# A change to a kernel

A Trainium2 kernel in raw Bass. Each change is traced through the code before it is run; then its result is given, and at the end why.

## The inputs

From the reference program:

~~~python
D_MODEL = 1024
BATCH = 1
SEQ = 1024
DEPTH = 1
CTX_LEN = 256
GRID_W = 64
N_MOD = 9
EPS = 1e-6
D_FF = 2816
ATTN_HEADS = 8
ATTN_KV_HEADS = 2
HEAD_DIM = 64
ROPE_AXIS_DIM = HEAD_DIM // 2
ROPE_THETA = 10000.0
BLOCK_Q = 128
GLA_HEADS = 4
GLA_DK = 64
GLA_DV = 128
GLA_RANK = 16
GLA_GATE_NORM = 16.0
GLA_CHUNK = 64
ATTN_Q_W = ATTN_HEADS * HEAD_DIM
ATTN_KV_W = ATTN_KV_HEADS * HEAD_DIM
GLA_K_W = GLA_HEADS * GLA_DK
GLA_V_W = GLA_HEADS * GLA_DV
N_BRANCH = 2
IN_SIZES = (ATTN_Q_W, ATTN_KV_W, ATTN_KV_W, GLA_K_W, GLA_K_W, GLA_V_W, GLA_V_W, 2 * GLA_RANK, N_BRANCH * D_MODEL)
IN_SPLITS = tuple(int(v) for v in np.cumsum(IN_SIZES)[:-1])
IN_WIDTH = int(sum(IN_SIZES))
kernel_name = "hybrid_gqa_gla_macaron_dit_layer"
_drawn_inputs = setup_inputs
def setup_inputs(seed: int = 0) -> dict:
    key = jax.random.key(seed)
    ks = jax.random.split(key, 19)
    def nrm(k, shape, scale):
        return jax.random.normal(k, shape, jnp.float32) * scale
    D = D_MODEL
    return {
        "x": nrm(ks[0], (BATCH, SEQ, D), 1.0),
        "c": nrm(ks[1], (BATCH, D), 1.0),
        "ctx": nrm(ks[2], (BATCH, CTX_LEN, D), 1.0),
        "c_ctx": nrm(ks[3], (D,), 1.0),
        "w_mod": nrm(ks[4], (DEPTH, D, N_MOD * D), 0.5 * D ** -0.5),
        "b_mod": nrm(ks[5], (DEPTH, N_MOD * D), 0.02),
        "g_norm": 1.0 + nrm(ks[6], (DEPTH, 3, D), 0.02),
        "w_ffn_up": nrm(ks[7], (DEPTH, 2, D, 2 * D_FF), D ** -0.5),
        "w_ffn_down": nrm(ks[8], (DEPTH, 2, D_FF, D), D_FF ** -0.5),
        "w_in": nrm(ks[9], (DEPTH, D, IN_WIDTH), D ** -0.5),
        "g_q": 1.0 + nrm(ks[10], (DEPTH, HEAD_DIM), 0.02),
        "g_k": 1.0 + nrm(ks[11], (DEPTH, HEAD_DIM), 0.02),
        "w_decay": nrm(ks[12], (DEPTH, 2, GLA_RANK, GLA_K_W), GLA_RANK ** -0.5),
        "b_decay": nrm(ks[13], (DEPTH, 2, GLA_K_W), 0.1),
        "g_gla": 1.0 + nrm(ks[14], (DEPTH, GLA_DV), 0.02),
        "w_branch": nrm(ks[15], (DEPTH, N_BRANCH, ATTN_Q_W, D), ATTN_Q_W ** -0.5),
        "b_gate": nrm(ks[16], (DEPTH, N_BRANCH * D), 0.1),
        "w_out": nrm(ks[17], (DEPTH, D, D), D ** -0.5),
        "g_final": 1.0 + nrm(ks[18], (D,), 0.02),
    }
def setup_inputs(seed=0):
    import zlib
    import numpy as np
    out = dict(_drawn_inputs(seed))
    spreads = {}
    factors = {'ctx': 5.422,
     'c_ctx': 4.585,
     'b_mod': 3.422,
     'g_norm': 8.0,
     'g_q': 8.0,
     'g_k': 8.0,
     'w_decay': 2.808,
     'b_decay': 8.0,
     'g_gla': 8.0,
     'b_gate': 8.0,
     'g_final': 2.904}
    for name, (base, spread) in spreads.items():
        noise = np.random.default_rng([zlib.crc32(name.encode()), seed]).standard_normal(out[name].shape)
        drawn = base * np.exp(spread * noise) if base else spread * noise
        out[name] = __import__('jax').numpy.asarray(drawn.astype(out[name].dtype))
    for name, factor in factors.items():
        out[name] = (out[name] * factor).astype(out[name].dtype)
    return out
~~~

## The kernel

This version passes the check below. Parts that the changes do not touch are left out, as marked.

~~~python
from contextlib import ExitStack
import concourse.bass as bass
from concourse import mybir
import numpy as np
F32 = mybir.dt.float32
F32R = mybir.dt.float32r
I32 = mybir.dt.int32
ALU = mybir.AluOpType
ACT = mybir.ActivationFunctionType
AX_X = mybir.AxisListType.X
P = 128
D = 1024
KT = D // P
SEQ = 1024
CTX = 256
TOK = SEQ + CTX
D_FF = 2816
EPS = 1e-6
HEADS, KV_HEADS, HD = 8, 2, 64
GLA_HEADS, DK, DV = 4, 64, 128
RANK = 16
GATE_NORM = 16.0
GRID_W = 64
ROPE_THETA = 10000.0
SCALE = HD ** -0.5
LAT = [(0, 512), (512, 512)]
ALL = LAT + [(1024, 256)]
C_Q, C_K, C_V = 0, 512, 640
C_GQ, C_GK, C_GV, C_GZ, C_LOW, C_GATE = 768, 1024, 1280, 1792, 2304, 2336
A_BMOD, A_GNORM, A_GFINAL, A_BGATE, A_C = 0, 72, 96, 104, 120
B_CCTX, B_BDEC, B_GGLA, B_GQ, B_GK = 0, 8, 12, 13, 14
B_ROWS = 15
N_LEVELS = 7
K_ID, K_ONES, K_BLK, K_PERM, K_MASK = 0, 1, 2, 3, 4
N_CONST = K_MASK + N_LEVELS
PANEL0 = 2
CHUNK = 128
N_CHUNKS = TOK // CHUNK
LAT_CHUNKS = SEQ // CHUNK
# ... lines 40 to 52 left out
def rope_tables():
    axis = HD // 2
    freqs = np.float32(ROPE_THETA) ** (-np.arange(0, axis, 2, dtype=np.float32) / np.float32(axis))
    t = np.arange(SEQ)
    row, col = (t // GRID_W).astype(np.float32), (t % GRID_W).astype(np.float32)
    ang = np.concatenate([row[:, None] * freqs, col[:, None] * freqs], axis=-1).astype(np.float32)
    d = np.arange(P)
    sign = np.where(d % HD < HD // 2, -1, 1).astype(np.float32)
    cos, sin = np.cos(ang).T, np.sin(ang).T
    return np.stack([cos[d % axis], sin[d % axis] * sign[:, None]]).astype(np.float32)
def build(nc, x, c, ctx_in, c_ctx, w_mod, b_mod, g_norm, w_ffn_up, w_ffn_down, w_in, g_q, g_k,
# ... lines 64 to 66 left out
    def at(name, kb, shape, dt=F32):
        return nc.alloc_sbuf_tensor_at(name, [P, *shape], dt, offset=base + int(kb * 1024))
    def sem(name):
        return stack.enter_context(nc.semaphore(name))
# ... lines 71 to 101 left out
    psum = stack.enter_context(nc.psum_tensor("psum", [P, 8 * 512], F32))
# ... lines 103 to 121 left out
    def split_panel(dve, p, n=1024):
        q, par = p
        dve.wait_ge(raw_loaded[par], 16 * q)
        dve.wait_ge(panel_used, 2 * q + par - 1)
        nc.vector.tensor_copy(wh[:, par, 0:n], raw[:, par, 0:n]).then_inc(panel_split, 1)
        dve.wait_ge(panel_split, 4 * q + 2 * par + 1)
        nc.vector.tensor_tensor(wl[:, par, 0:n], raw[:, par, 0:n], wh[:, par, 0:n].bitcast(F32),
                                ALU.subtract).then_inc(panel_split, 1)
    def pn(p):
        return (p // 2, p % 2)
    def load_panel(sp, p, dst, src):
        q, par = p
        sp.wait_ge(panel_split, 4 * q + 2 * par - 2)
        sp.dma_start(dst, src).then_inc(raw_loaded[par], 16)
    def wait_panel(pe, p):
        q, par = p
        pe.wait_ge(panel_split, 4 * q + 2 * par + 2)
    def three(pe, o, hi_w, lo_w, hi_x, lo_x, first, last):
        pe.matmul(o, hi_w, hi_x, start=first, stop=False)
        pe.matmul(o, hi_w, lo_x, start=False, stop=False)
        return pe.matmul(o, lo_w, hi_x, start=False, stop=last)
    MOD_BLOCKS = 9 * D // 512
    MOD_GROUP = MOD_BLOCKS // 3
    MOD_LATE = 4 * MOD_GROUP
    def mod_slot(p):
        return (mod_raw if p < MOD_LATE else mod_raw_late)[p % 3]
    def mod_load(sp, p):
        n, half = p // 2, p % 2
        if p >= 3:
            sp.wait_ge(mod_product, p - 2)
        src = w_mod[0].rearrange("(k p) n -> p k n", p=P)[:, 4 * half:4 * half + 4, n * 512:(n + 1) * 512]
        sp.dma_start(mod_slot(p)[:, :, :], src).then_inc(mod_loaded[p % 3], 16)
    def load_sp(sp):
        rows = lambda a: a.rearrange("(r c) -> r c", c=P)
        vec = [
            (vec_a[A_BMOD:A_BMOD + 72, :], rows(b_mod[0])),
            (vec_a[A_GNORM:A_GNORM + 24, :], g_norm[0].rearrange("i (r c) -> (i r) c", c=P)),
            (vec_a[A_GFINAL:A_GFINAL + 8, :], rows(g_final)),
            (vec_a[A_BGATE:A_BGATE + 16, :], rows(b_gate[0])),
            (vec_a[A_C:A_C + 8, :], rows(c[0])),
            (vec_b[B_CCTX:B_CCTX + 8, :], rows(c_ctx)),
            (vec_b[B_BDEC:B_BDEC + 4, :], b_decay[0].rearrange("i (r c) -> (i r) c", c=P)),
            (vec_b[B_GGLA:B_GGLA + 1, :], g_gla),
            (vec_b[B_GQ:B_GQ + 1, 0:HD], g_q), (vec_b[B_GQ:B_GQ + 1, HD:P], g_q),
            (vec_b[B_GK:B_GK + 1, 0:HD], g_k), (vec_b[B_GK:B_GK + 1, HD:P], g_k),
        ]
        sp.dma_start(cst[:, :, :], consts.rearrange("p (n c) -> p n c", c=P)).then_inc(const_loaded, 16)
        for dst, src in vec:
            sp.dma_start(dst, src).then_inc(vec_loaded, 16)
        for i in range(TOK // P):
            src = x[0, i * P:(i + 1) * P, :] if i < SEQ // P else ctx_in[0, i * P - SEQ:(i + 1) * P - SEQ, :]
            sp.dma_start(x_rows[:, i, :], src).then_inc(rows_loaded[i], 16)
        for p in range(MOD_LATE):
            mod_load(sp, p)
    N_VEC_DMA = 12
    def load_pe(pe):
        pe.wait_ge(const_loaded, 16)
        pe.wait_ge(vec_loaded, 16 * N_VEC_DMA)
        pe.transpose(ps[7][:, 0:P], vec_a[:, :], ident).then_inc(cols_ready, 1)
        pe.transpose(ps[7][:, P:P + B_ROWS], vec_b[0:B_ROWS, :], ident[0:B_ROWS, 0:B_ROWS]).then_inc(cols_ready, 1)
        for i in range(TOK // P):
            pe.wait_ge(rows_loaded[i], 16)
            for q in range(2):
                u = 2 * i + q
                if u >= 6:
                    pe.wait_ge(turn_evac_s if q else turn_evac_v, (u - 6) // 2 + 1)
                for k in range(4):
                    mm = pe.transpose(ps[u % 6][:, k * P:(k + 1) * P],
                                      x_rows[:, i, (4 * q + k) * P:(4 * q + k + 1) * P], ident)
                mm.then_inc(turned, 1)
        pe.wait_ge(silu_c_done, 2)
        pe.wait_ge(cols_copied, 3)
        pe.wait_ge(turn_evac_v, 10)
        pe.wait_ge(turn_evac_s, 10)
    def mod_pe(pe, blocks, to_turn):
        def turn(n):
            pe.wait_ge(mod_copied, n + 1)
            for q in range(4):
                m = 4 * (n % MOD_GROUP) + q
                mm = pe.transpose(ps[3 + n // MOD_GROUP][:, 2 * m:2 * m + 2],
                                  mod_row[0:2, n % 2, q * P:(q + 1) * P], ident[0:2, 0:2])
            mm.then_inc(mod_turned, 1)
        for n in blocks:
            if n >= 2:
                pe.wait_ge(mod_copied, n - 1)
            for half in range(2):
                p = 2 * n + half
                pe.wait_ge(mod_loaded[p % 3], 16 * (p // 3 + 1))
                for k in range(4):
                    mm = pe.matmul(ps[6 + n % 2][0:2, :], silu_c[:, 4 * half + k, :], mod_slot(p)[:, k, :],
                                   start=(p % 2 == 0 and k == 0), stop=(p % 2 == 1 and k == 3))
                mm.then_inc(mod_product, 1)
            if n - 2 in to_turn:
                turn(n - 2)
        for n in blocks[-2:]:
            if n in to_turn:
                turn(n)
    def mod_copy(dve, n):
        dve.wait_ge(mod_product, 2 * (n + 1))
        if n >= 2:
            dve.wait_ge(mod_turned, n - 1)
        nc.vector.tensor_copy(mod_row[0:2, n % 2, :], ps[6 + n % 2][0:2, :]).then_inc(mod_copied, 1)
    def mod_finish(dve, i):
        dve.wait_ge(mod_turned, MOD_GROUP * (i + 1))
        nc.vector.tensor_tensor(modv[:, 24 * i:24 * i + 24, :],
                                ps[3 + i][:, 0:48].rearrange("p (n s) -> p n s", s=2),
                                cols_a[:, A_BMOD + 24 * i:A_BMOD + 24 * i + 24].unsqueeze(2)
                                .to_broadcast([P, 24, 2]), ALU.add).then_inc(mod_evac, 1)
        dve.wait_ge(mod_evac, i + 1)
        nc.vector.scalar_tensor_tensor(
            coef[:, i, :, :], modv[:, 8 * (3 * i + 1):8 * (3 * i + 2), :], 1.0,
            cols_a[:, A_GNORM + 8 * i:A_GNORM + 8 * i + 8].unsqueeze(2).to_broadcast([P, 8, 2]),
            ALU.add, ALU.mult).then_inc(coef_done, 1)
        nc.vector.tensor_scalar(gates[:, i, :, :], modv[:, 8 * (3 * i + 2):8 * (3 * i + 3), :],
                                1.0 if i == 1 else 0.5, None, ALU.mult).then_inc(coef_done, 1)
    def turn_evac(nc_copy, q, done):
        for i in range(TOK // P):
            u = 2 * i + q
            nc_copy(u, h0[:, 4 * q:4 * q + 4, i * P:(i + 1) * P],
                    ps[u % 6][:, :].rearrange("p (k t) -> p k t", k=4)).then_inc(done, 1)
    def load_act(act):
        act.wait_ge(cols_copied, 3)
        nc.scalar.activation(silu_c[:, :, 0], cols_a[:, A_C:A_C + 8], ACT.Silu).then_inc(silu_c_done, 1)
        nc.scalar.activation(silu_c[:, :, 1], cols_b[:, B_CCTX:B_CCTX + 8], ACT.Silu).then_inc(silu_c_done, 1)
        def copy(u, o, i):
            act.wait_ge(turned, u + 1)
            return nc.scalar.activation(o, i, ACT.Copy)
        turn_evac(copy, 1, turn_evac_s)
    def load_dve(dve):
        nc.vector.memset(eps, EPS).then_inc(cols_copied, 1)
        dve.wait_ge(cols_ready, 2)
        nc.vector.tensor_copy(cols_a[:, :], ps[7][:, 0:P]).then_inc(cols_copied, 1)
        nc.vector.tensor_copy(cols_b[:, 0:B_ROWS], ps[7][:, P:P + B_ROWS]).then_inc(cols_copied, 1)
        def copy(u, o, i):
            dve.wait_ge(turned, u + 1)
            return nc.vector.tensor_copy(o, i)
        turn_evac(copy, 0, turn_evac_v)
        dve.wait_ge(cols_copied, 3)
    class Norm:
        sq_done, sq_used = sem("sq_done"), sem("sq_used")
        root_done, rstd_done = sem("root_done"), sem("rstd_done")
        scaled, hi_done, lo_done = sem("scaled"), sem("hi_done"), sem("lo_done")
        total_done = sem("total_done")
        def __init__(self, c0, i, h, hi, lo, chunks, final=None):
            self.i, self.h, self.hi, self.lo, self.chunks, self.final = i, h, hi, lo, chunks, final
            self.c0, self.u0 = c0, KT * c0
        def normed(self, eng, c):
            eng.wait_ge(self.lo_done, self.u0 + KT * (c + 1))
        def act(self, act, ready, early=False):
            C = len(self.chunks)
            def square(c, k):
                t0, w = self.chunks[c]
                u = c * KT + k
                ready(act, c, k)
                if u >= 2:
                    act.wait_ge(self.sq_used, self.u0 + u - 1)
                nc.scalar.activation(sq[:, u % 2, 0:w], self.h[:, k, t0:t0 + w], ACT.Square)\
                    .then_inc(self.sq_done, 1)
            def root(c):
                t0, w = self.chunks[c]
                if early:
                    act.wait_ge(self.total_done, c + 1)
                else:
                    act.wait_ge(self.sq_used, self.u0 + KT * (c + 1))
                nc.scalar.activation(rstd[:, t0:t0 + w], ps[c][:, 0:w], ACT.Sqrt, bias=eps, scale=1.0 / D)\
                    .then_inc(self.root_done, 1)
            def high(c, k):
                t0, w = self.chunks[c]
                s = 1 if t0 >= SEQ else 0
                u = c * KT + k
                act.wait_ge(self.scaled, self.u0 + u + 1)
                nc.scalar.activation(self.hi[:, k, t0:t0 + w], norm_t[:, u % 2, 0:w], ACT.Identity,
                                     bias=modv[:, 8 * 3 * self.i + k, s:s + 1]).then_inc(self.hi_done, 1)
            if early:
                for c in range(C):
                    for k in range(KT):
                        square(c, k)
                    root(c)
            else:
                for k in range(KT):
                    square(0, k)
            for c in range(C):
                if not early:
                    root(c)
                for k in range(KT):
                    if self.final is None:
                        high(c, k)
                    if c + 1 < C and not early:
                        square(c + 1, k)
        def pe(self, pe):
            for c, (t0, w) in enumerate(self.chunks):
                for k in range(KT):
                    u = c * KT + k
                    pe.wait_ge(self.sq_done, self.u0 + u + 1)
                    pe.matmul(ps[c][:, 0:w], ones, sq[:, u % 2, 0:w], start=(k == 0), stop=(k == KT - 1))\
                        .then_inc(self.sq_used, 1)
        def early_sums(self, dve):
            for c, (t0, w) in enumerate(self.chunks):
                acc = sq_sum[:, c % 2, 0:w]
                for k in range(KT):
                    u = c * KT + k
                    dve.wait_ge(self.sq_done, u + 1)
                    if k == 0:
                        if c >= 2:
                            dve.wait_ge(self.total_done, c - 1)
                        nc.vector.tensor_copy(acc, sq[:, u % 2, 0:w]).then_inc(self.sq_used, 1)
                    else:
                        dve.wait_ge(self.sq_used, u)
                        nc.vector.tensor_tensor(acc, acc, sq[:, u % 2, 0:w], ALU.add).then_inc(self.sq_used, 1)
        def early_pe(self, pe):
            for c, (t0, w) in enumerate(self.chunks):
                pe.wait_ge(self.sq_used, KT * (c + 1))
                pe.matmul(ps[c][:, 0:w], ones, sq_sum[:, c % 2, 0:w], start=True, stop=True)\
                    .then_inc(self.total_done, 1)
        def inverse(self, dve, c):
            t0, w = self.chunks[c]
            dve.wait_ge(self.root_done, self.c0 + c + 1)
            nc.vector.reciprocal(rstd[:, t0:t0 + w], rstd[:, t0:t0 + w]).then_inc(self.rstd_done, 1)
        def dve(self, dve, after=lambda u: None, early=False):
            n = len(self.chunks)
            if self.final is None:
                dve.wait_ge(coef_done, 2 * (self.i + 1))
            def lo(u):
                c, k = divmod(u, KT)
                t0, w = self.chunks[c]
                s = 1 if t0 >= SEQ else 0
                dve.wait_ge(self.hi_done, self.u0 + u + 1)
                nc.vector.scalar_tensor_tensor(self.lo[:, k, t0:t0 + w], norm_t[:, u % 2, 0:w],
                                               modv[:, 8 * 3 * self.i + k, s:s + 1],
                                               self.hi[:, k, t0:t0 + w].bitcast(F32), ALU.add, ALU.subtract)\
                    .then_inc(self.lo_done, 1)
            for c, (t0, w) in enumerate(self.chunks):
                if not early:
                    self.inverse(dve, c)
                dve.wait_ge(self.rstd_done, self.c0 + c + 1)
                for k in range(KT):
                    u = c * KT + k
                    if self.final is not None:
                        nc.vector.scalar_tensor_tensor(self.final[:, k, t0:t0 + w], self.h[:, k, t0:t0 + w],
                                                       cols_a[:, A_GFINAL + k:A_GFINAL + k + 1],
                                                       rstd[:, t0:t0 + w], ALU.mult, ALU.mult)\
                            .then_inc(self.scaled, 1)
                        continue
                    s = 1 if t0 >= SEQ else 0
                    if u >= 2:
                        dve.wait_ge(self.lo_done, self.u0 + u - 1)
                    nc.vector.scalar_tensor_tensor(norm_t[:, u % 2, 0:w], self.h[:, k, t0:t0 + w],
                                                   coef[:, self.i, k, s:s + 1], rstd[:, t0:t0 + w],
                                                   ALU.mult, ALU.mult).then_inc(self.scaled, 1)
                    if u >= 1:
                        lo(u - 1)
                    after(u)
            if self.final is None:
                lo(n * KT - 1)
    class Ffn:
        GROUPS = D_FF // 256
        def __init__(self, tag, f, gate_i, h, norm, hid_hi, hid_lo, chunks, panel0):
            self.f, self.gate_i, self.h, self.norm = f, gate_i, h, norm
            self.hh, self.hl, self.chunks, self.panel0 = hid_hi, hid_lo, chunks, panel0
            self.up_done = sem(f"up_done_{tag}")
            self.a_free = sem(f"a_free_{tag}")
            self.b_free = sem(f"b_free_{tag}")
            self.hid_done = sem(f"hid_done_{tag}")
            self.down_done = sem(f"down_done_{tag}")
            self.down_free = sem(f"down_free_{tag}")
            self.end_panel = panel0 + 6 * self.GROUPS
            self.down_banks = (6, 7, 5) if len(chunks) == 3 else (6, 7, 2, 5)
            self.n_down = len(self.down_banks)
        def run(self, eng, body):
            with eng.Fori(0, self.GROUPS - 1) as g:
                body(g, False)
            body(self.GROUPS - 1, True)
        def panel(self, g, j):
            return (3 * g + (self.panel0 + j) // 2, (self.panel0 + j) % 2)
        def slot(self, j):
            return (self.panel0 + j) % 2
        def sp(self, sp):
            up = w_ffn_up[0, self.f].rearrange("(k p) n -> p k n", p=P)
            down = w_ffn_down[0, self.f].rearrange("(k p) n -> p k n", p=P)
            def body(g, last):
                for j in range(4):
                    col = g * 256 + (j // 2) * P + (j % 2) * D_FF
                    load_panel(sp, self.panel(g, j), raw[:, self.slot(j), :].rearrange("p (k n) -> p k n", k=KT),
                               up[:, :, bass.ds(col, P)])
                for j in range(4, 6):
                    load_panel(sp, self.panel(g, j), raw[:, self.slot(j), :].rearrange("p (k n) -> p k n", k=2),
                               down[:, bass.ds(g * 2, 2), (j - 4) * 512:(j - 3) * 512])
            self.run(sp, body)
        def pe(self, pe):
            C = len(self.chunks)
            def body(g, last):
                for j in range(4):
                    t, half = j // 2, j % 2
                    wait_panel(pe, self.panel(g, j))
                    for c, (t0, w) in enumerate(self.chunks):
                        if j == 0:
                            self.norm.normed(pe, c)
                        pe.wait_ge(self.b_free if half else self.a_free, g * (2 * C) + (t * C + c + 1))
                        if j == 1 and c == 2:
                            pe.wait_ge(self.down_free, g * (8 * C) + self.n_down)
                        o = ps[c + 3 * half][:, 0:w]
                        for k in range(KT):
                            mm = three(pe, o, wh[:, self.slot(j), k * P:(k + 1) * P],
                                       wl[:, self.slot(j), k * P:(k + 1) * P],
                                       self.norm.hi[:, k, t0:t0 + w], self.norm.lo[:, k, t0:t0 + w],
                                       k == 0, k == KT - 1)
                        mm.then_inc(self.up_done if c < C - 1 else panel_used, 1)
                for j in range(4, 6):
                    wait_panel(pe, self.panel(g, j))
                    for n in range(4):
                        for c, (t0, w) in enumerate(self.chunks):
                            i = ((j - 4) * 4 + n) * C + c
                            if j == 4 and n == 0:
                                pe.wait_ge(self.hid_done, g * (4 * C) + 2 * (C + c) + 2)
                            pe.wait_ge(self.down_free, g * (8 * C) + (i + 1))
                            o = ps[self.down_banks[i % self.n_down]][:, 0:w]
                            for k in range(2):
                                cols = slice(k * 512 + n * P, k * 512 + (n + 1) * P)
                                mm = three(pe, o, wh[:, self.slot(j), cols], wl[:, self.slot(j), cols],
                                           self.hh[:, k, t0:t0 + w], self.hl[:, k, t0:t0 + w], k == 0, k == 1)
                            mm.then_inc(self.down_done if not (n == 3 and c == C - 1) else panel_used, 1)
            self.run(pe, body)
        def wait_up(self, eng, g, t, half, c):
            C = len(self.chunks)
            if c < C - 1:
                eng.wait_ge(self.up_done, g * (4 * (C - 1)) + ((2 * t + half) * (C - 1) + c + 1))
            else:
                eng.wait_ge(panel_used, g * 6 + (self.panel0 + 2 * t + half + 1))
        def act(self, act):
            C = len(self.chunks)
            act.sem_inc(self.a_free, C)
            def body(g, last):
                for t in range(2):
                    for c, (t0, w) in enumerate(self.chunks):
                        self.wait_up(act, g, t, 0, c)
                        act.wait_ge(self.b_free, g * (2 * C) + (t * C + c + 1))
                        nc.scalar.activation(silu_a[:, c, 0:w], ps[c][:, 0:w], ACT.Silu).then_inc(self.a_free, 1)
            self.run(act, body)
        def dve(self, dve):
            C = len(self.chunks)
            dve.sem_inc(self.b_free, C)
            dve.sem_inc(self.down_free, self.n_down)
            def hidden(g, t):
                for c, (t0, w) in enumerate(self.chunks):
                    u = t * C + c
                    self.wait_up(dve, g, t, 1, c)
                    dve.wait_ge(self.a_free, g * (2 * C) + (u + C + 1))
                    nc.vector.tensor_tensor(prod[:, c % 2, 0:w], silu_a[:, c, 0:w], ps[3 + c][:, 0:w],
                                            ALU.mult).then_inc(self.b_free, 1)
                    dve.wait_ge(self.b_free, g * (2 * C) + (u + C + 1))
                    nc.vector.tensor_copy(self.hh[:, t, t0:t0 + w], prod[:, c % 2, 0:w]).then_inc(self.hid_done, 1)
                    dve.wait_ge(self.hid_done, g * (4 * C) + (2 * u + 1))
                    nc.vector.tensor_tensor(self.hl[:, t, t0:t0 + w], prod[:, c % 2, 0:w],
                                            self.hh[:, t, t0:t0 + w].bitcast(F32), ALU.subtract)\
                        .then_inc(self.hid_done, 1)
            def residual(g, j, ns):
                for n in ns:
                    for c, (t0, w) in enumerate(self.chunks):
                        i = ((j - 4) * 4 + n) * C + c
                        if n == 3 and c == C - 1:
                            dve.wait_ge(panel_used, g * 6 + (self.panel0 + j + 1))
                        else:
                            dve.wait_ge(self.down_done, g * (8 * C - 2) + (i - (j - 4) + 1))
                        s = 1 if t0 >= SEQ else 0
                        k = (j - 4) * 4 + n
                        hk = self.h[:, k, t0:t0 + w]
                        nc.vector.scalar_tensor_tensor(hk, ps[self.down_banks[i % self.n_down]][:, 0:w], gates[:, self.gate_i, k, s:s + 1],
                                                       hk, ALU.mult, ALU.add).then_inc(self.down_free, 1)
            def body(g, last):
                for j in range(6):
                    if j < 4:
                        split_panel(dve, self.panel(g, j + 1))
                    if j in (1, 3):
                        hidden(g, j // 2)
                    if j == 4:
                        dve.wait_ge(self.down_free, g * (8 * C) + self.n_down)
                    if j >= 4:
                        residual(g, j, (0,))
                        if not (last and j == 5):
                            split_panel(dve, self.panel(g, j + 1))
                        residual(g, j, (1, 2, 3))
            self.run(dve, body)
        def wait_end(self, eng):
            eng.wait_ge(self.down_free, self.n_down + 8 * len(self.chunks) * self.GROUPS)
    def result_pe(pe, ready):
        for i in range(SEQ // P):
            ready(pe, i)
            for q in range(2):
                u = 2 * i + q
                if u >= 6:
                    pe.wait_ge(fin_evac_s if q else fin_evac_v, (u - 6) // 2 + 1)
                for k in range(4):
                    mm = pe.transpose(ps[2 + u % 6][:, k * P:(k + 1) * P],
                                      y_fin[:, 4 * q + k, i * P:(i + 1) * P], ident)
                mm.then_inc(fin_turned, 1)
    def result_copy(eng, q, copy, done):
        for i in range(SEQ // P):
            u = 2 * i + q
            eng.wait_ge(fin_turned, u + 1)
            copy(y_rows[:, i, q * 512:(q + 1) * 512], ps[2 + u % 6][:, :]).then_inc(done, 1)
    def result_sp(sp):
        for i in range(SEQ // P):
            sp.wait_ge(fin_evac_v, i + 1)
            sp.wait_ge(fin_evac_s, i + 1)
            sp.dma_start(out[0, i * P:(i + 1) * P, :], y_rows[:, i, :]).then_inc(out_stored[i % 2], 16)
        for b in range(2):
            sp.wait_ge(out_stored[b], 16 * (SEQ // P // 2))
# ... lines 529 to 574 left out
    h_dram = nc.dram_tensor("h_saved", (P, KT, SEQ), F32, kind="Internal").ap()
    gate_dram = nc.dram_tensor("gates_saved", (20, P, SEQ), F32, kind="Internal").ap()
    win = [(C_K, P, ALL, lambda t0, w: k_f[:, t0:t0 + w]), (C_V, P, ALL, lambda t0, w: v_f[:, t0:t0 + w])]
    win += [(C_GK + i * P, P, ALL, lambda t0, w, i=i: gk_f[:, i, t0:t0 + w]) for i in range(2)]
    win += [(C_GV + i * P, P, ALL, lambda t0, w, i=i: gv_f[:, i, t0:t0 + w]) for i in range(4)]
    win += [(C_LOW, 2 * RANK, ALL, lambda t0, w: low_f[0:2 * RANK, t0:t0 + w])]
    win += [(C_Q + i * P, P, LAT, lambda t0, w, i=i: q_f[:, i, t0:t0 + w]) for i in range(4)]
    win += [(C_GQ + i * P, P, LAT, lambda t0, w, i=i: gq_f[:, i, t0:t0 + w]) for i in range(2)]
    N_KEPT = len(win)
    win += [(C_GZ + i * P, P, LAT, i) for i in range(4)]
# ... lines 585 to 589 left out
    def win_sp(sp, panel0, ffn0, norm):
        w = w_in[0].rearrange("(k p) n -> p k n", p=P)
        for i, (col, width, _, _) in enumerate(win):
            p = panel0 + i
            load_panel(sp, pn(p), raw[:, p % 2, 0:KT * width].rearrange("p (k n) -> p k n", k=KT),
                       w[:, :, col:col + width])
            if i == 0:
                ffn0.wait_end(sp)
                sp.dma_start(h_dram, h0[:, :, 0:SEQ]).then_inc(h_saved, 16)
# ... lines 599 to 640 left out
    def win_dve(dve, panel0):
        for i, (_, width, _, _) in enumerate(win):
            if i >= 1:
                split_panel(dve, pn(panel0 + i), KT * width)
# ... lines 645 to 653 left out
    def gla_setup_sp(sp):
        sp.wait_ge(panel_split, 2 * merge_p0)
        mod_load(sp, MOD_LATE)
        mod_load(sp, MOD_LATE + 1)
        sp.wait_ge(dec_zero, 1)
        sp.dma_start(wdec[0:RANK, 0:256], w_decay[0, 0]).then_inc(dec_loaded, 16)
        sp.dma_start(wdec[RANK:2 * RANK, 256:512], w_decay[0, 1]).then_inc(dec_loaded, 16)
        for n in range(4):
            sp.wait_ge(saved[n], 16 * 10)
        for p in range(MOD_LATE + 2, 2 * MOD_BLOCKS):
            mod_load(sp, p)
# ... lines 665 to 672 left out
    def gla_state_pe(pe, n_win_units):
# ... lines 674 to 681 left out
        for u, (j, c) in enumerate(dec_units):
            t0, w = ALL[c]
            if u >= 2:
                pe.wait_ge(g_min, u - 1)
            pe.matmul(ps[u % 2][:, 0:w], wdec[0:2 * RANK, j * P:(j + 1) * P], low_f[0:2 * RANK, t0:t0 + w],
                      start=True, stop=True).then_inc(g_logit, 1)
        def turn_keys(s):
            d, ch, _, _ = steps[s]
            if s >= 2:
                pe.wait_ge(g_kcopy, s - 1)
            for t in range(2):
                mm = pe.transpose(ps[s % 2][:, t * P:(t + 1) * P], kk[:, 2 * d + t, ch * P:(ch + 1) * P], ident)
            mm.then_inc(g_kt, 1)
        pe.wait_ge(g_vcopy, N_CHUNKS)
        mod_pe(pe, range(2 * MOD_GROUP, MOD_BLOCKS), range(2 * MOD_GROUP, MOD_BLOCKS))
        pe.wait_ge(g_kk, 4)
        turn_keys(0)
# ... lines 699 to 711 left out
    def gla_state_act(act):
# ... lines 713 to 715 left out
        for u, (j, c) in enumerate(dec_units):
            t0, w = ALL[c]
            b = cols_b[:, B_BDEC + j:B_BDEC + j + 1]
            act.wait_ge(g_logit, u + 1)
# ... lines 720 to 737 left out
    def gla_state_dve(dve):
        nc.vector.memset(wdec[0:2 * RANK, :], 0.0).then_inc(dec_zero, 1)
        for u, (j, c) in enumerate(dec_units):
            t0, w = ALL[c]
            b = cols_b[:, B_BDEC + j:B_BDEC + j + 1]
            dve.wait_ge(g_abs, u + 1)
# ... lines 744 to 746 left out
        for j in range(4):
# ... lines 748 to 750 left out
            for ch in range(N_CHUNKS):
# ... lines 752 to 756 left out
                nc.vector.tensor_tensor_scan(o, ones, i, 0.0, ALU.mult, ALU.add).then_inc(g_scan, 1)
            mod_copy(dve, 2 * MOD_GROUP + j)
        dve.wait_ge(g_scan, 4 * N_CHUNKS)
        for j in range(4):
# ... lines 761 to 763 left out
        def decayed_keys(j):
            dve.wait_ge(g_dexp, j + 1)
            nc.vector.tensor_tensor(kk[:, j, :], dexp[:, j % 2, :], gk_f[:, j % 2, :], ALU.mult).then_inc(g_kk, 1)
# ... lines 767 to 775 left out
        decayed_keys(3)
        for n in range(2 * MOD_GROUP + 4, MOD_BLOCKS):
            mod_copy(dve, n)
        mod_finish(dve, 2)
        dve.wait_ge(g_elast, 1)
# ... lines 781 to 799 left out
    N_SCORES = N_LEVELS + 1
    def bank_of(par, cc):
        return 2 * (cc // 2) + par
    def gla_intra_pe(pe):
        for hf in range(2):
            for lv in range(N_SCORES):
                g = hf * N_SCORES + lv
                pe.wait_ge(g_qk, 2 * g + 2)
                if g >= 2:
                    pe.wait_ge(g_pred, 4 * (g - 1))
                if lv == 1 and hf > 0:
                    pe.wait_ge(g_oc, 4 * hf)
                if g == 0:
# ... lines 813 to 854 left out
        def outputs(hf):
            dve.wait_ge(g_oz, hf + 1)
            for cp in range(2):
                for par in range(2):
                    src = ps[4 + 2 * cp + par][:, :].rearrange("p (c t i) -> p t c i", c=2, t=2)
                    dst = gla_o[:, par::2, hf * 512 + cp * 256:hf * 512 + cp * 256 + 256]\
                        .rearrange("p t (c i) -> p t c i", c=2)
                    nc.vector.tensor_copy(dst, src).then_inc(g_oc, 1)
# ... lines 863 to 874 left out
                def halves(a):
                    v = a.rearrange("p t (n r s) -> p t n r s", r=2, s=s)
                    return v[:, :, :, 0, :], v[:, :, :, 1, :]
# ... lines 878 to 888 left out
            def products(lv):
                g = hf * N_LEVELS + lv - 1
                dve.wait_ge(g_eq, 2 * g + 2)
                if lv >= 2 or hf > 0:
                    dve.wait_ge(g_sc, hf * N_SCORES + lv - 1)
                nc.vector.scalar_tensor_tensor(qcs[lv % 2][:, :, :], gq_f[:, :, tok], DK ** -0.5,
                                               eqs[lv % 2][:, :, :], ALU.mult, ALU.mult).then_inc(g_qk, 1)
                nc.vector.tensor_tensor(kcs[lv % 2][:, :, :], gk_f[:, :, tok], eks[lv % 2][:, :, :], ALU.mult)\
                    .then_inc(g_qk, 1)
# ... lines 898 to 930 left out
    def gla_out_sp(sp):
        for n in range(4):
            sp.wait_ge(saved[n], 16 * 10)
        sp.wait_ge(g_oz, 2)
        sp.dma_start(gz_s[:, :, :], gate_dram[0:4].rearrange("n p t -> p n t")).then_inc(z_loaded, 16)
    def gla_out_act(act):
        def square(u):
            hd, c = o_units[u]
            if u >= 2:
                act.wait_ge(o_ss, u - 1)
            nc.scalar.activation(sq[:, u % 2, :], gla_o[:, hd, c * 512:(c + 1) * 512], ACT.Square).then_inc(o_sq, 1)
# ... lines 942 to 952 left out
    def gla_out_pe(pe):
        for u in range(8):
            pe.wait_ge(o_sq, u + 1)
            if u >= 4:
                pe.wait_ge(o_ln, u - 3)
            pe.matmul(ps[u % 4][:, :], ones, sq[:, u % 2, :], start=True, stop=True).then_inc(o_ss, 1)
# ... lines 959 to 974 left out
    qk_copies = [4 if kind == "k" else 2 for kind, _, _ in qk_units]
    qk_blocks = [(4 * c if kind == "k" else 10 + 8 * t + 4 * c, 4 * c if kind == "k" else 8 * t + 4 * c, ALL[c][1] // P)
                 for kind, t, c in qk_units]
    rope_loaded, k_sq, k_ss, k_root, k_inv, k_spread, k_r_done, k_norm, k_perm, k_a, k_b, k_rot, k_hi, k_lo = (
# ... lines 979 to 981 left out
    def qk_src(unit):
        kind, t, c = unit
        t0, w = ALL[c]
        if kind == "k":
            return k_f[:, t0:t0 + w], t0, w
        return q_f[:, t, t0:t0 + w], t0, w
    def qk_sp(sp):
        sp.dma_start(rope_t[:, :, :], rope.rearrange("a p t -> p a t")).then_inc(rope_loaded, 16)
    def qk_act(act):
        def square(u):
            src, _, w = qk_src(qk_units[u])
            if u >= 2:
                act.wait_ge(k_ss, u - 1)
            nc.scalar.activation(qk_sq[:, u % 2, 0:w], src, ACT.Square).then_inc(k_sq, 1)
# ... lines 996 to 1005 left out
        for u, (kind, t, c) in enumerate(qk_units):
            t0, w = ALL[c]
            act.wait_ge(k_rot, u + 1)
            for half in range(2):
# ... lines 1010 to 1057 left out
    def qk_dve(dve):
# ... lines 1059 to 1069 left out
        def low(u):
            kind, t, c = qk_units[u]
            t0, w = ALL[c]
            dve.wait_ge(k_hi, sum(qk_copies[:u + 1]))
            for half in range(2):
# ... lines 1075 to 1112 left out
    N_K_LO = sum(qk_copies)
# ... lines 1114 to 1117 left out
    Q_BLOCKS = SEQ // P
    N_STEP = HEADS * Q_BLOCKS
    N_PAIR = N_STEP // 2
    TGROUPS = [(0, 4), (4, 8), (8, 10)]
    TG = len(TGROUPS)
    K_TILES = TOK // P
    def latent_scores(i):
        return psum[:, SEQ * (i % 2):SEQ * (i % 2 + 1)]
    context_scores = ps[4][:, 0:CTX]
    def turned_of(i, r):
        a, b = TGROUPS[r]
        return ps[5 + (TG * i + r) % 2][:, 0:(b - a) * P]
    def att_pe(pe):
        pe.wait_ge(k_lo, N_K_LO)
        pe.wait_ge(v_lo, 3)
        def score(i, context):
            hd, qt = divmod(i, Q_BLOCKS)
            kv = hd // (HEADS // KV_HEADS)
            if context and i >= 1:
                pe.wait_ge(exp_ctx, i)
            if not context and i >= 2:
                pe.wait_ge(exp_lat, i - 1)
            for t0, w in ALL[2:] if context else LAT:
                o = context_scores if context else latent_scores(i)[:, t0:t0 + w]
                q = qs[:, hd, qt * P:(qt + 1) * P]
# ... lines 1143 to 1145 left out
        def turn(i, groups):
            pe.wait_ge(exp_lat, i + 1)
            pe.wait_ge(dg_done, i + 1)
            for r in groups:
                a, b = TGROUPS[r]
                n = TG * i + r
                if n >= 2:
                    pe.wait_ge(p_lo, n - 1)
                for kt in range(a, b):
                    mm = pe.matmul(turned_of(i, r)[:, (kt - a) * P:(kt - a + 1) * P],
                                   probs[i % 3][:, kt * P:(kt + 1) * P], diag[:, i % 2, :], start=True, stop=True)
                mm.then_inc(t_done, 1)
        def values(v, tiles):
            kv = 2 * v // Q_BLOCKS // (HEADS // KV_HEADS)
            pe.wait_ge(p_lo, 2 * TG * (v + 1))
            if v >= 1:
                pe.wait_ge(os_done, v)
            o = ps[7][:, 0:256]
            for kt in tiles:
                w = vv[:, kt, kv, :, :].rearrange("p a d -> p (a d)")
                pe.matmul(o, w, pth[:, v % 2, kt, :], start=(kt == 0), stop=False)
                mm = pe.matmul(o, w, ptl[:, v % 2, kt, :], start=False, stop=(kt == K_TILES - 1))
            if K_TILES - 1 in tiles:
                mm.then_inc(pv_done, 1)
# ... lines 1170 to 1183 left out
    def att_act(act):
        def exp_context(i):
            act.wait_ge(nm_done, i + 1)
            if i >= 3:
                act.wait_ge(t_done, TG * (i - 2))
            nc.scalar.activation(probs[i % 3][:, SEQ:TOK], context_scores, ACT.Exp, bias=nmax[:, i:i + 1],
                                 scale=SCALE, accum_out=rs[:, i, 1:2]).then_inc(exp_ctx, 1)
        def exp_latent(i):
            nc.scalar.activation(probs[i % 3][:, 0:SEQ], latent_scores(i), ACT.Exp, bias=nmax[:, i:i + 1],
                                 scale=SCALE, accum_out=rs[:, i, 0:1]).then_inc(exp_lat, 1)
        def high(i, groups):
            v = i // 2
            if v >= 2:
                act.wait_ge(pv_done, v - 1)
            for r in groups:
                a, b = TGROUPS[r]
                act.wait_ge(t_done, TG * i + r + 1)
                nc.scalar.activation(pth[:, v % 2, a:b, (i % 2) * P:(i % 2 + 1) * P],
                                     turned_of(i, r).rearrange("p (k q) -> p k q", q=P), ACT.Copy).then_inc(p_hi, 1)
        def fold(v):
            act.wait_ge(pv_done, v + 1)
            if v >= 2:
                act.wait_ge(os_done, v - 1)
            nc.scalar.activation(att_t[0:HD, 0, v % 2, :], ps[7][HD:P, 0:256], ACT.Copy)\
                .then_inc(ot_done, 1)
        for i in range(N_STEP + 4):
# ... lines 1210 to 1213 left out
            if i < N_STEP:
                exp_latent(i)
            if i >= 5 and i % 2 == 1:
                fold((i - 5) // 2)
            if 1 <= i <= N_STEP:
                high(i - 1, (0, 1))
    def att_dve(dve):
        def maxima(i):
            dve.wait_ge(s_lat, i + 1)
            nc.vector.reduce_max(mtot[:, i, 0:1], latent_scores(i), AX_X).then_inc(mx_done, 1)
            dve.wait_ge(s_ctx, i + 1)
            nc.vector.reduce_max(mtot[:, i, 1:2], context_scores, AX_X).then_inc(mx_done, 1)
        def bias(i):
            dve.wait_ge(mx_done, 2 * (i + 1))
            nc.vector.tensor_scalar(nmax[:, i:i + 1], mtot[:, i, 0:1], mtot[:, i, 1:2], -SCALE, ALU.max, ALU.mult)\
                .then_inc(nm_done, 1)
        def low(i, r):
            v = i // 2
            a, b = TGROUPS[r]
            q = slice((i % 2) * P, (i % 2 + 1) * P)
            dve.wait_ge(p_hi, TG * i + r + 1)
            nc.vector.tensor_tensor(ptl[:, v % 2, a:b, q], turned_of(i, r).rearrange("p (k q) -> p k q", q=P),
                                    pth[:, v % 2, a:b, q].bitcast(F32), ALU.subtract).then_inc(p_lo, 1)
        def total(i):
            dve.wait_ge(exp_ctx, i + 1)
            dve.wait_ge(exp_lat, i + 1)
            nc.vector.tensor_tensor(rtot[:, i:i + 1], rs[:, i, 0:1], rs[:, i, 1:2], ALU.add).then_inc(rt_done, 1)
        def inverse(i):
            dve.wait_ge(rt_done, i + 1)
            nc.vector.reciprocal(rinv[:, i:i + 1], rtot[:, i:i + 1]).then_inc(ri_done, 1)
        def diagonal(i):
            dve.wait_ge(ri_done, i + 1)
            if i >= 2:
                dve.wait_ge(t_done, TG * (i - 1))
            nc.vector.tensor_scalar(diag[:, i % 2, :], ident, rinv[:, i:i + 1], None, ALU.mult).then_inc(dg_done, 1)
# ... lines 1249 to 1263 left out
        for i in range(N_STEP + 5):
# ... lines 1265 to 1271 left out
            if before:
                inverse(i - 1)
            for r in range(TG):
                if 2 <= i < N_STEP + 2:
                    low(i - 2, r)
                if r == 0 and before:
                    diagonal(i - 1)
                if i >= 6 and i % 2 == 0:
                    finish((i - 6) // 2, r)
    gate_loaded = [sem("gate_loaded0"), sem("gate_loaded1")]
# ... lines 1282 to 1331 left out
    def merge_dve(dve, panel0):
# ... lines 1333 to 1356 left out
        for n in range(KT):
# ... lines 1358 to 1361 left out
                dve.wait_ge(h_back, 16)
            for c, (t0, w) in enumerate(LAT):
                if c == 0:
                    dve.wait_ge(w_done, n + 1)
                else:
                    dve.wait_ge(panel_used, p + 1)
                hk = h1[:, n, t0:t0 + w]
                nc.vector.scalar_tensor_tensor(hk, ps[(2 * n + c) % 8][:, :], gates[:, 1, n, 0:1], hk,
                                               ALU.mult, ALU.add).then_inc(w_res, 1)
    norm0 = Norm(0, 0, h0, nh0, nl0, ALL)
    ffn0 = Ffn("f0", 0, 0, h0, norm0, hidh0, hidl0, ALL, PANEL0)
    norm1 = Norm(3, 1, h0, nh0, nl0, ALL)
    win_p0 = ffn0.end_panel
    merge_p0 = win_p0 + len(win)
    norm2 = Norm(6, 2, h1, n1h, n1l, LAT)
    ffn1_p0 = merge_p0 + 2 * KT
    ffn1 = Ffn("f1", 1, 2, h1, norm2, hidh1, hidl1, LAT, ffn1_p0)
    norm3 = Norm(8, 0, h1, None, None, LAT, final=y_fin)
    def once(f):
        return lambda eng, c, k: f(eng) if (c, k) == (0, 0) else None
    block = stack.enter_context(nc.Block())
    @block.sync
    def _(sp):
        load_sp(sp)
        ffn0.sp(sp)
        win_sp(sp, win_p0, ffn0, norm1)
        gla_setup_sp(sp)
        gla_out_sp(sp)
        qk_sp(sp)
        merge_sp(sp, merge_p0)
        ffn1.sp(sp)
        result_sp(sp)
    @block.scalar
    def _(act):
        load_act(act)
        def ready0(act):
            act.wait_ge(turn_evac_v, 10)
            act.wait_ge(turn_evac_s, 10)
        norm0.act(act, once(ready0), early=True)
        ffn0.act(act)
        norm1.act(act, once(ffn0.wait_end))
        win_act(act, win_p0)
        gla_state_act(act)
        gla_intra_act(act)
        gla_out_act(act)
        qk_act(act)
        att_act(act)
        norm2.act(act, once(lambda a: a.wait_ge(w_res, 16)))
        ffn1.act(act)
        norm3.act(act, once(ffn1.wait_end))
        result_copy(act, 1, lambda o, i: nc.scalar.activation(o, i, ACT.Copy), fin_evac_s)
    @block.tensor
    def _(pe):
        pe.sem_inc(panel_used, PANEL0)
        load_pe(pe)
        mod_pe(pe, range(0, 2), ())
        norm0.early_pe(pe)
        mod_pe(pe, range(2, MOD_GROUP), range(0, MOD_GROUP))
        mod_pe(pe, range(MOD_GROUP, 2 * MOD_GROUP), range(MOD_GROUP, 2 * MOD_GROUP))
        ffn0.pe(pe)
        norm1.pe(pe)
        win_pe(pe, win_p0, norm1)
        gla_state_pe(pe, len(win_units))
        gla_intra_pe(pe)
        gla_out_pe(pe)
        qk_pe(pe)
        att_pe(pe)
        merge_pe(pe, merge_p0)
        norm2.pe(pe)
        ffn1.pe(pe)
        norm3.pe(pe)
        result_pe(pe, lambda pe, i: pe.wait_ge(norm3.scaled, norm3.u0 + KT * (1 + i // 4)) if i % 4 == 0 else None)
    @block.vector
    def _(dve):
        dve.sem_inc(panel_split, 2 * PANEL0)
        load_dve(dve)
        dve.wait_ge(turn_evac_s, 10)
        norm0.early_sums(dve)
        for n in range(MOD_GROUP):
            mod_copy(dve, n)
            if 1 <= n <= len(ALL):
                norm0.inverse(dve, n - 1)
        mod_finish(dve, 0)
        due = {4: 6, 9: 7, 13: 8, 18: 9}
        norm0.dve(dve, lambda u: mod_copy(dve, due[u]) if u in due else None, early=True)
        split_panel(dve, pn(PANEL0))
        for n in range(MOD_GROUP + len(due), 2 * MOD_GROUP):
            mod_copy(dve, n)
        mod_finish(dve, 1)
        ffn0.dve(dve)
        ffn0.wait_end(dve)
        split_panel(dve, pn(win_p0))
        norm1.dve(dve)
        win_dve(dve, win_p0)
        dve.wait_ge(win_evac, len(win_units))
        gla_state_dve(dve)
        gla_intra_dve(dve)
        gla_out_dve(dve)
        qk_dve(dve)
        att_dve(dve)
        merge_dve(dve, merge_p0)
        dve.wait_ge(w_res, 16)
        split_panel(dve, pn(ffn1_p0))
        norm2.dve(dve)
        ffn1.dve(dve)
        ffn1.wait_end(dve)
        norm3.dve(dve)
        result_copy(dve, 0, lambda o, i: nc.vector.tensor_copy(o, i), fin_evac_v)
    stack.close()
_INS = ["x", "c", "ctx", "c_ctx", "w_mod", "b_mod", "g_norm", "w_ffn_up", "w_ffn_down", "w_in", "g_q", "g_k",
        "w_decay", "b_decay", "g_gla", "w_branch", "b_gate", "w_out", "g_final"]
_OUTS = [((1, SEQ, D), "float32")]
def kernel(**inputs):
    import numpy as _np
    import concourse.bacc as _bacc
    from concourse import mybir as _mybir
    from concourse.bass_utils import run_bass_kernel_spmd as _run
    nc = _bacc.Bacc("TRN2", target_bir_lowering=False, num_devices=1)
    arrays, args = {}, []
    given = {name: _np.ascontiguousarray(inputs[name]) for name in _INS}
    given["shape_consts"] = shape_constants()
    given["rope_tables"] = rope_tables()
    for name, a in given.items():
        arrays[f"in_{name}_dram"] = a
        args.append(nc.dram_tensor(f"in_{name}_dram", a.shape, _mybir.dt.from_np(a.dtype), kind="ExternalInput").ap())
    for i, (shape, dtype) in enumerate(_OUTS):
        dt = _mybir.dt.from_np(_np.dtype(dtype))
        args.append(nc.dram_tensor(f"out_{i}_dram", shape, dt, kind="ExternalOutput").ap())
    build(nc, *args)
    r = _run(nc, [arrays], core_ids=[0])
    got = tuple(r.results[0][f"out_{i}_dram"] for i in range(len(_OUTS)))
    return got[0]
~~~

## The check

Each version is built for the chip and then run in the instruction-level simulator with its race detector on. The run must end, and the outputs must be finite and agree with the reference within bounds. A version can fail by a data race, a semaphore race, a deadlock, NaN or inf, wrong values, a read of memory that it has not written, or a refusal by the build. The simulator fills memory that was never written with NaN and refuses most reads of bytes that still belong to an earlier tile.

## Change 1, to the kernel above

~~~diff
--- before.py
+++ after.py
@@ -213,7 +213,7 @@
                 mm.then_inc(mod_product, 1)
             if n - 2 in to_turn:
                 turn(n - 2)
-        for n in blocks[-2:]:
+        for n in (blocks[-1] - 1, blocks[-1]):
             if n in to_turn:
                 turn(n)
     def mod_copy(dve, n):
@@ -315,7 +315,7 @@
                     pe.wait_ge(self.sq_done, self.u0 + u + 1)
                     pe.matmul(ps[c][:, 0:w], ones, sq[:, u % 2, 0:w], start=(k == 0), stop=(k == KT - 1))\
                         .then_inc(self.sq_used, 1)
-        def early_sums(self, dve):
+        def early_sums(self, dve, after):
             for c, (t0, w) in enumerate(self.chunks):
                 acc = sq_sum[:, c % 2, 0:w]
                 for k in range(KT):
@@ -328,11 +328,13 @@
                     else:
                         dve.wait_ge(self.sq_used, u)
                         nc.vector.tensor_tensor(acc, acc, sq[:, u % 2, 0:w], ALU.add).then_inc(self.sq_used, 1)
-        def early_pe(self, pe):
+                after(c)
+        def early_pe(self, pe, after):
             for c, (t0, w) in enumerate(self.chunks):
                 pe.wait_ge(self.sq_used, KT * (c + 1))
                 pe.matmul(ps[c][:, 0:w], ones, sq_sum[:, c % 2, 0:w], start=True, stop=True)\
                     .then_inc(self.total_done, 1)
+                after(c)
         def inverse(self, dve, c):
             t0, w = self.chunks[c]
             dve.wait_ge(self.root_done, self.c0 + c + 1)
@@ -1415,8 +1417,8 @@
         pe.sem_inc(panel_used, PANEL0)
         load_pe(pe)
         mod_pe(pe, range(0, 2), ())
-        norm0.early_pe(pe)
-        mod_pe(pe, range(2, MOD_GROUP), range(0, MOD_GROUP))
+        norm0.early_pe(pe, lambda c: mod_pe(pe, (c + 2,), (c,)))
+        mod_pe(pe, range(5, MOD_GROUP), range(3, MOD_GROUP))
         mod_pe(pe, range(MOD_GROUP, 2 * MOD_GROUP), range(MOD_GROUP, 2 * MOD_GROUP))
         ffn0.pe(pe)
         norm1.pe(pe)
@@ -1436,11 +1438,10 @@
         dve.sem_inc(panel_split, 2 * PANEL0)
         load_dve(dve)
         dve.wait_ge(turn_evac_s, 10)
-        norm0.early_sums(dve)
-        for n in range(MOD_GROUP):
+        norm0.early_sums(dve, lambda c: mod_copy(dve, c))
+        for n in range(3, MOD_GROUP):
+            norm0.inverse(dve, n - 3)
             mod_copy(dve, n)
-            if 1 <= n <= len(ALL):
-                norm0.inverse(dve, n - 1)
         mod_finish(dve, 0)
         due = {4: 6, 9: 7, 13: 8, 18: 9}
         norm0.dve(dve, lambda u: mod_copy(dve, due[u]) if u in due else None, early=True)
~~~

### Trace

1. The hunks in order.
 - `mod_pe`: the trailing loop runs over `(blocks[-1] - 1, blocks[-1])` instead of `blocks[-2:]`. It decides which `turn(n)` calls close a call (`mod_row`, `ps[3..5]`, `mod_turned`).
 - `early_sums` takes `after` and calls `after(c)` at the end of each chunk (DVE).
 - `early_pe` takes `after` and calls it after each ones-matmul (PE).
 - PE block: blocks 2, 3, 4 move into `early_pe` with turns 0, 1, 2; block 5 follows with turns 3, 4, 5.
 - DVE block: copies 0, 1, 2 move into `early_sums`; copies 3, 4, 5 follow, each preceded by `inverse(n - 3)`.
 Touched: `ps[0..2]`, `ps[3]`, `ps[6]`, `ps[7]`, `sq_sum`, `mod_row`, `rstd`; semaphores `sq_used`, `total_done`, `root_done`, `rstd_done`, `mod_product`, `mod_copied`, `mod_turned`.

2. Is every turn issued once and in order? MOD_BLOCKS = 18 and MOD_GROUP = 6.
 - `mod_pe(range(0, 2), ())`: the trailing pair is 0, 1, and nothing is in `()`.
 - `((2,), (0,))`: `n - 2 = 0` gives turn 0; the trailing pair 1, 2 is not in `(0,)`.
 - `((3,), (1,))`: turn 1; trailing 2, 3 give nothing.
 - `((4,), (2,))`: turn 2; trailing 3, 4 give nothing.
 - `(range(5, 6), range(3, 6))`: block 5, then turn 3; trailing 4, 5 give turns 4 and 5. Old slicing would have given only 5 here, so the new tuple is what supplies turn 4.
 - `range(6, 12)` trails 10, 11 and `range(12, 18)` trails 16, 17, as before.
 The order 0..5 is complete, and `mod_turned` reaches 6 for `mod_finish(dve, 0)`.

3. Do `mod_product` and the loads keep their counts? Each block increments twice, in order 0, 1, 2, 3, 4, 5. Block 2 uses p = 4, 5, block 5 uses p = 10, 11. `mod_load` waits `mod_product >= p - 2`: p = 4 needs 2, after block 0; p = 10 needs 8, after block 3. Slot p = 10 is `p % 3 = 1`, last read by p = 7, whose increment is number 8. PE waits `16 * (p // 3 + 1)` = 64 for p = 10, the fourth DMA on that slot. The start and stop flags depend on p and k alone. Each slot has its own semaphore, as the Trainium skill's DMA page asks of in-flight transfers.

4. Can PE and DVE now wait on each other? Order on DVE: sums c0, copy 0, sums c1, copy 1, sums c2, copy 2, inverse 0, copy 3, inverse 1, copy 4, inverse 2, copy 5. Order on PE: blocks 0 and 1, ones c0, block 2, turn 0, ones c1, block 3, turn 1, ones c2, block 4, turn 2, block 5, turns 3, 4, 5.
 - First trip: sums c0 bring `sq_used` to 8. Copy 0 needs `mod_product >= 2`, met by block 0. Ones c0 needs 8. Block 2 needs `mod_copied >= 1`, turn 0 the same; both follow copy 0, which waits for nothing later on PE.
 - Middle trip: ACT runs `root(0)` after `total_done >= 1`, then squares c1. Sums c1 reach 16 with no PE wait. Copy 1 needs product 4, met by block 1. Ones c1 needs 16, block 3 needs copied 2.
 - Sums c2: k = 0 waits `total_done >= 1`, met by ones c0; the squares of c2 wait for `root(1)`, which needs `total_done >= 2`. Ones c1 sits behind block 2 and turn 0, both needing only copied 1, so it gets through.
 The chain advances; the tail remains.

5. Tail of the chain. Copy 2 needs product 6 (block 2) and turned 1 (turn 0); both precede ones c1 on PE. Ones c2 needs `sq_used >= 24`, reached before copy 2. Block 4 needs copied 3. Inverse 0 needs `root_done >= 1`. Copy 3 needs product 8 and turned 2, from block 3 and turn 1. Block 5 needs copied 4. Inverse 1 needs root 2; copy 4 needs product 10 and turned 3. Turn 3 needs copied 4. Inverse 2 needs root 3, which needs `total_done >= 3` from ones c2, placed before block 4. Copy 5 needs product 12 and turned 4. Turns 4 and 5 need copied 5 and 6. No cycle arises, the ready wait on DMA aside.

6. Are PSUM banks shared by engines at once? The Trainium skill's PSUM page says two engines on one bank and quadrant collide, and that reads count. Ones matmuls and `root` use `ps[0]`, `ps[1]`, `ps[2]`. The moved products use `ps[6 + n % 2]` and the turns `ps[3]`. On `ps[6]`: block 2 writes after `mod_copied >= 1`, the end of copy 0's read; block 4 after 3. On `ps[7]`: block 3 after 2, block 5 after 4; block 1 follows `cols_copied >= 3`. On `ps[3]`: the load-phase evacuations ended with `turn_evac_v` and `turn_evac_s >= 10` in `load_pe`; its next reader, `mod_finish`, waits turned 6. Separate banks and full waits remain on every pair.

7. Could a turn disturb an accumulation? A product group for block n is complete before `turn(n - 2)` is issued, and the turn's bank is 3 while products sit in 6 and 7. Each ones matmul is a single start/stop group. Clearing bits in one bank leaves the others alone, per the same page.

8. Is `mod_row` overwritten early? Copy n writes slot `n % 2`. Copy 2 waits turned 1, copy 3 turned 2, copy 5 turned 4. Each is the last reader of that slot. PE reads follow `mod_copied >= n + 1`, increments from DVE alone in order.

9. Are the accumulator slots safe with copies between chunks? c0 uses `sq_sum[0]`, c1 `[1]`, c2 `[0]` again after `total_done >= 1`, when ones c0 has read it. Within a chunk `sq_used >= u` covers the same-engine read after write, at c = 1, k = 1 with u = 9. The inserted copy changes neither semaphore. ACT's rewrite of `sq` waits `sq_used >= u - 1`, unaffected.

10. `rstd`: `inverse(c)` waits `root_done >= c + 1` and all three run before `norm0.dve` waits `rstd_done` 1, 2, 3. Its in-place operands are SBUF on DVE, unchanged.

11. Could `mod_row`, now written during the sums, alias a live buffer? Its allocation is left out. In the passing order copy 0 had no wait for ones c1 or c2, so it could already overlap their reads of both `sq_sum` slots and ACT's later root writes. The new liveness adds mainly `sq`, and no printed line shows an overlap. `mod_raw` was already being loaded from the start.

12. Weighing: no fault has been found. The riskiest new access is block 2's write to `ps[6]` amid the norm's sums, closed by `pe.wait_ge(mod_copied, n - 1)` with copy 0 placed after chunk 0. The unseen layout of `mod_row` is the residual doubt. The forecast is that the version passes.

Verdict before the run: it passes the check (chance of passing: 95 in 100).

### Result

The version passed the check.

## Why change 1 passed

A near version deadlocked:

~~~text
DeadlockException: Deadlock detected!
simulate(): machine quiescent with 20 timeline(s) still parked — deadlock:
  core 0 I-10929: parked on SemWait { wait: SyncWait { sync_type: semaphore, id: 127, ant_name: Some("mod_turned"), wait_mode: sem_ge_imm, wait_value: Some(6), wait_reg: None }, receive_overhead_ns: 7 }
  core 0 I-14645: parked on SemWait { wait: SyncWait { sync_type: semaphore, id: 96, ant_name: Some("barrier_Pool_Activation_PE_DVE_SP_gather"), wait_mode: sem_ge_imm, wait_value: Some(4), wait_reg: None }, receive_overhead_ns: 8 }
[cut]
~~~

From that version to this one:

~~~diff
--- before.py
+++ after.py
@@ -214,6 +214,6 @@
             if n - 2 in to_turn:
                 turn(n - 2)
-        for n in blocks:
-            if n in to_turn and n + 2 not in blocks:
+        for n in (blocks[-1] - 1, blocks[-1]):
+            if n in to_turn:
                 turn(n)
     def mod_copy(dve, n):
~~~

The easiest place to break is the PE call `mod_pe(pe, range(5, MOD_GROUP), range(3, MOD_GROUP))`. It holds one block, 5, but must issue turns 3, 4 and 5. The in-loop `turn(n - 2)` gives 3, and the closing `for n in (blocks[-1] - 1, blocks[-1]):` gives 4 and 5, although 4 is not in `blocks`. The turns are then 0 to 5, once each, so `mod_turned` reaches 6.

The near version closed with `for n in blocks:` and `n + 2 not in blocks`. For block 5 that yields turn 5 alone, so turn 4 is never issued. The increments come from turns 0, 1, 2, 3 and 5, which makes 5. Copy 5 still passes, since it needs 4. `mod_finish(dve, 0)` waits for `MOD_GROUP * (i + 1)` = 6, the value in the message's `mod_turned` wait. The message names no engine; that wait is likely the one on DVE. PE adds nothing later: block 8 needs `mod_copied` at 7, which lies behind that wait.

The rule comes from the code and the message: a `wait_ge` needs reachable increments that add up to at least its value. The interleaving itself is free of a cycle, since block 2 needs only `mod_copied` at 1, which copy 0 gives before DVE starts chunk 1.

The trace in hindsight. The forecast was right. Step 2 decided it: it lists the turns of each call and sees that the new tuple "is what supplies turn 4"; steps 4 and 5 close the new order of PE, DVE and ACT. One claim in step 11 is false: that copy 0 could already overlap the reads of both `sq_sum` slots. In the old order copy 0 followed the sums of c2, whose squares follow `root(1)` on ACT, and `root(1)` waits `total_done >= 2`; ones c1 had therefore read `sq_sum[1]`, and only the read of `sq_sum[0]` by ones c2 could still overlap. The new liveness thus adds `sq_sum[1]` as well as `sq`. Step 11 also rested on the left-out allocation of `mod_row`; the pass shows no failure from that overlap in the simulator and settles nothing about the chip.

To carry over. When a software-pipelined helper is called with smaller block ranges, list the trailing items that each call issues, above all for a one-block call, and compare their sum with the consumer's wait value.
